# A change to a kernel

A Trainium2 kernel in Tile. Each change is traced through the code before it is run; then its result is given, and at the end why.

## The inputs

From the reference program:

~~~python
D_MODEL = 1024
BATCH = 1
SEQ = 1024
DEPTH = 1
CHUNK = 64
NORM_EPS = 1e-6
BRANCH_WIDTH = D_MODEL // 2
N_BRANCH = 3
GLA_HEADS = 4
GLA_DK = BRANCH_WIDTH // GLA_HEADS
GLA_DV = BRANCH_WIDTH // GLA_HEADS
GLA_RANK = 16
GLA_GATE_NORM = 16.0
S5_GROUP_CH = 16
S5_GROUPS = BRANCH_WIDTH // S5_GROUP_CH
S5_STATE = 64
S5_WIDTH = S5_GROUPS * S5_GROUP_CH
ML_HEADS = 4
ML_DH = BRANCH_WIDTH // ML_HEADS
ML_CONV = 4
D_FF = 2816
FFN_CONV = 3
GLA_QK = GLA_HEADS * GLA_DK
GLA_V = GLA_HEADS * GLA_DV
ML_W = ML_HEADS * ML_DH
IN_SPLITS = (GLA_QK, GLA_QK, GLA_V, GLA_RANK, GLA_V, S5_WIDTH,
             ML_W, ML_W, ML_W, ML_HEADS, ML_HEADS, ML_W, N_BRANCH * D_MODEL)
D_IN = sum(IN_SPLITS)
SPLIT_POINTS = tuple(int(v) for v in np.cumsum(IN_SPLITS)[:-1])
kernel_name = "hybrid_gla_s5_mlstm_convffn"
~~~

The reference program's inputs, by name, type and shape:

~~~text
x: float32 [1, 1024, 1024]
norm_mix_pre: float32 [1, 1024]
norm_mix_post: float32 [1, 1024]
norm_ffn_pre: float32 [1, 1024]
norm_ffn_post: float32 [1, 1024]
w_in: float32 [1, 1024, 7704]
gla_w_gk: float32 [1, 16, 512]
gla_b_gk: float32 [1, 512]
gla_norm: float32 [1, 128]
gla_w_proj: float32 [1, 512, 1024]
s5_a_re: float32 [1, 32, 64]
s5_a_im: float32 [1, 32, 64]
s5_log_dt: float32 [1, 32]
s5_b_re: float32 [1, 32, 64, 16]
s5_b_im: float32 [1, 32, 64, 16]
s5_c_re: float32 [1, 32, 16, 64]
s5_c_im: float32 [1, 32, 16, 64]
s5_d: float32 [1, 32, 16]
s5_w_glu: float32 [1, 512, 512]
s5_b_glu: float32 [1, 512]
s5_w_proj: float32 [1, 512, 1024]
ml_conv_w: float32 [1, 4, 1024]
ml_conv_b: float32 [1, 1024]
ml_b_i: float32 [1, 4]
ml_b_f: float32 [1, 4]
ml_w_proj: float32 [1, 512, 1024]
w_out: float32 [1, 1024, 1024]
ffn_w_up: float32 [1, 1024, 2816]
ffn_w_gate: float32 [1, 1024, 2816]
ffn_conv_w: float32 [1, 3, 2816]
ffn_conv_b: float32 [1, 2816]
ffn_w_down: float32 [1, 2816, 1024]
~~~

## The kernel

This version passes the check below. Parts that the changes do not touch are left out, as marked.

~~~python
import math
from contextlib import ExitStack
import concourse.bass as bass
import concourse.tile as tile
from concourse import mybir
from concourse._compat import with_exitstack
from concourse.masks import make_identity
F32 = mybir.dt.float32
F32R = mybir.dt.float32r
I32 = mybir.dt.int32
AF = mybir.ActivationFunctionType
ALU = mybir.AluOpType
AX = mybir.AxisListType
PSUM = bass.MemoryType.PSUM
DRAM = bass.MemoryType.DRAM
S = 1024
D = 1024
W = 512
RAW = 1
H = 4
DH = 128
DFF = 2816
NF = DFF // 128
EPS = 1e-6
C_Q, C_K, C_V, C_LR, C_R, C_SU = 0, 512, 1024, 1536, 1552, 2064
C_MQ, C_MK, C_MV, C_MI, C_MF, C_MO, C_G = 2576, 3088, 3600, 4112, 4116, 4120, 4632
@with_exitstack
def hybrid_layer(ctx: ExitStack, tc: tile.TileContext, a, out, dbg=None):
    nc = tc.nc
    pe, dve, act, pool, sync = nc.tensor, nc.vector, nc.scalar, nc.gpsimd, nc.sync
    const = ctx.enter_context(tc.tile_pool(name="const", bufs=1))
    wpool = ctx.enter_context(tc.tile_pool(name="w", bufs=2))
    small = ctx.enter_context(tc.tile_pool(name="small", bufs=4))
    ps2 = ctx.enter_context(tc.tile_pool(name="ps2", bufs=2, space=PSUM))
    ps1 = ctx.enter_context(tc.tile_pool(name="ps1", bufs=1, space=PSUM))
    dram = ctx.enter_context(tc.tile_pool(name="dram", bufs=1, space=DRAM))
    def big():
        return ps2.tile([128, 2, 512], F32, tag="z", name="z")
    def bank(shape):
        return ps1.tile(shape, F32, tag="m", name="m", bufs=3)
    wide = [False]
    def bank2(shape):
        if wide[0]:
            return bank(shape)
        return ps1.tile(shape, F32, tag="q", name="q", bufs=1)
    ident = const.tile([128, 128], F32, name="ident")
    make_identity(nc, ident)
    neghalf = const.tile([128, 8], F32, name="neghalf")
    pool.memset(neghalf, -0.5)
    pow_ins = []
    def rstd_of(ssq, n, width):
        r = small.tile([128, n], F32, tag="rstd", name="rstd")
        pool.tensor_scalar(r, ssq, 1.0 / width, EPS, op0=ALU.mult, op1=ALU.add)
        pow_ins.append(pool.tensor_tensor(r, r, neghalf[:, 0:n], op=ALU.pow))
        return r
    def after(first, then):
        tc.add_manual_dep(then.ins, first.ins.name,
                          mybir.DependencyInfo(mybir.DependencyClass.NoSync, mybir.DependencyReason.DATA),
                          reason="order")
    chain = [False]
    tail = {}
    def ordered(eng, ins):
        if chain[0]:
            if eng in tail:
                after(tail[eng], ins)
            tail[eng] = ins
        return ins
    def split(hi, lo, src):
        return (ordered("act", act.copy(hi, src)),
                ordered("dve", dve.tensor_tensor(lo, src, hi.bitcast(F32), op=ALU.subtract)))
    def load_w(srcs, rows, cols, late=None, keep=None):
        raw = wpool.tile([128, rows, cols], F32, tag="raw", name="raw", bufs=RAW)
        hi, lo = keep or [wpool.tile([128, rows, cols], F32R, tag=q, name=q) for q in ("hi", "lo")]
        for dst, src in srcs(raw):
            sync.dma_start(dst, src)
        if late is None:
            split(hi, lo, raw)
        else:
            late.append((hi, lo, raw))
        return hi, lo
    def col_tiles(w, cols):
        n = len(cols)
        return load_w(
            lambda raw: [
                (raw[:, :, i * 128:(i + 1) * 128],
                 w[:, c:c + 128].rearrange("(k p) c -> p k c", p=128))
                for i, c in enumerate(cols)
            ],
            w.shape[0] // 128, n * 128)
    def wide_tile(w, c0, n):
        return load_w(lambda raw: [(raw, w[:, c0:c0 + n].rearrange("(k p) c -> p k c", p=128))],
                      w.shape[0] // 128, n)
    def chan_major(wt, i, xh, xl, ps=None, ns=(0, 1)):
# ... lines 94 to 98 left out
        for k in range(nk):
            for p, (l, r) in enumerate(((hi, xh), (hi, xl), (lo, xh))):
                for n in ns:
                    pe.matmul(ps[:, n, :], l[:, k, c], r(k, n),
                              start=(k == 0 and p == 0), stop=(k == nk - 1 and p == 2))
            if k == 3 and midway:
                midway[0]()
        return ps
    midway = []
    def flat(ps):
        return ps.rearrange("p a b -> p (a b)")
    GSTD = 2
    RATE = 0.5
    v_dram = [dram.tile([8, 128, W], F32, name=f"v{b}") for b in range(2)]
    su_dram = dram.tile([8, 128, W], F32, name="su")
    y_dram = [dram.tile([128, S], F32, name=f"y{j}") for j in range(4)]
    o_dram = [[dram.tile([128, S], F32, name=f"o{b}_{j}") for j in range(H)] for b in range(3)]
    x1_dram = [dram.tile([128, D], F32, name=f"x1_{i}") for i in range(8)]
    ustack, phase1 = ExitStack(), ExitStack()
    up = ustack.enter_context(tc.tile_pool(name="u", bufs=1, reuse_waits="tile"))
    uk = [tuple(up.tile([128, 4, S], F32R, name=f"u{kh}{q}") for q in "hl") for kh in range(2)]
    evp = phase1.enter_context(tc.tile_pool(name="ev", bufs=2))
    s5p = phase1.enter_context(tc.tile_pool(name="s5", bufs=1))
    mc = phase1.enter_context(tc.tile_pool(name="mc", bufs=1))
    gp = phase1.enter_context(tc.tile_pool(name="g", bufs=14))
    def g(shape, dt=F32):
        return gp.tile(shape, dt, tag="g", name="g")
    def q4(shape):
        return s5p.tile(shape, F32, tag="q4", name="q4", bufs=9)
    def u_hi(k, n):
        return uk[k // 4][0][:, k % 4, n * 512:(n + 1) * 512]
    def u_lo(k, n):
        return uk[k // 4][1][:, k % 4, n * 512:(n + 1) * 512]
    w_in = a["w_in"][0]
    def transpose_split(src, hi_of, lo_of, first=None):
        for hf in range(2):
            ps = bank([128, 4, 128])
            for k in range(4):
                ins = pe.transpose(ps[:, k, :], src[:, (hf * 4 + k) * 128:(hf * 4 + k + 1) * 128], ident)
                if first is not None:
                    after(first, ins)
            split(hi_of(hf), lo_of(hf), ps)
    def tok_mm(wt, i, lhs, put, c0):
        hi, lo = wt
        ps = big()[:, 0, 0:hi.shape[2]]
        for k in range(8):
            for p, (l, r) in enumerate(((0, hi), (1, hi), (0, lo))):
                pe.matmul(ps, lhs(l, k, i), r[:, k, :],
                          start=(k == 0 and p == 0), stop=(k == 7 and p == 2))
        put(i, c0, ps)
    def tok_lhs(l, k, i):
        return uk[k // 4][l][:, k % 4, i * 128:(i + 1) * 128]
    def su_lhs(l, k, j):
        return uk[k // 4][l][:, k % 4, j::8]
    def put_dram(dst):
        def put(i, c0, ps):
            n = min(ps.shape[1], W - c0)
            t = evp.tile([128, n], F32, tag="ev", name="ev")
            ordered("act", act.copy(t, ps[:, 0:n]))
            sync.dma_start(dst[i, :, c0:c0 + n], t)
            if n < ps.shape[1]:
                ordered("act", act.copy(lif[:, i, :], ps[:, n:]))
        return put
    lif = mc.tile([128, 8, 24], F32, name="lif")
    VN = 268
    def load_x(i):
        xt = g([128, D])
        for hf in range(2):
            c = slice(hf * 512, (hf + 1) * 512)
            sync.dma_start(xt[:, c], a["x"][0, i * 128:(i + 1) * 128, c])
        return xt
    ones = mc.tile([128, 128], F32, name="ones")
# ... lines 171 to 180 left out
    for hf in range(2):
        ps = bank([128, 512])
        pe.matmul(ps, ones[0:1, :], grow[:, hf * 512:(hf + 1) * 512], start=True, stop=True)
        dve.tensor_copy(gain[:, hf * 512:(hf + 1) * 512], ps)
    xns = []
    def norm(i):
        if 0 < i < 5:
            xts.append(load_x(i + 3))
        xn = g([128, D])
        ssq = small.tile([128, 1], F32, tag="ssq", name="ssq")
        ordered("act", act.activation(xn, xts[i], AF.Square, accum_out=ssq))
        r = rstd_of(ssq, 1, D)
        ordered("dve", dve.scalar_tensor_tensor(out=xn, in0=xts[i], scalar=r[:, 0:1], in1=gain,
                                                op0=ALU.mult, op1=ALU.mult))
        xns.append(xn)
    def chunks(w, ks):
        hi, lo, raw = w
        for k in ks:
            split(hi[:, k:k + 2, :], lo[:, k:k + 2, :], raw[:, k:k + 2, :])
    chain[0] = True
    norm(0)
    chunks(late[0], (0,))
# ... lines 203 to 213 left out
            if i in (1, 2):
                chunks(late[1], (i * 4 - 4, i * 4 - 2))
            tok_mm(vw[0], i, tok_lhs, put_dram(v_dram[0]), 0)
        if i >= 2:
            tok_mm(vw[1], i - 2, tok_lhs, put_dram(v_dram[0]), VN)
    chain[0] = False
    triu = mc.tile([128, 128], F32, name="triu")
    pool.affine_select(triu, ones, pattern=[[1, 128]], compare_op=ALU.is_ge, fill=0.0,
                       base=0, channel_multiplier=-1)
    sgn = mc.tile([128, 1], F32, name="sgn")
    pool.memset(sgn[0:64], 1.0)
    pool.memset(sgn[64:128], -1.0)
    sgnpi = mc.tile([128, 1], F32, name="sgnpi")
    twopi = 2.0 * math.pi * (1.0 - 2.0 ** -22)
    pool.memset(sgnpi[0:64], twopi)
    pool.memset(sgnpi[64:128], -twopi)
    rows = g([64, 128])
    pool.memset(rows, 0.0)
    sync.dma_start(rows[0:32], a["ml_conv_w"][0].rearrange("t (j p) -> (t j) p", p=128))
    sync.dma_start(rows[32:40], a["ml_conv_b"][0].rearrange("(j p) -> j p", p=128))
    sync.dma_start(rows[40:44], a["gla_b_gk"][0].rearrange("(j p) -> j p", p=128))
    sync.dma_start(rows[44:48], a["s5_b_glu"][0].rearrange("(j p) -> j p", p=128))
    sync.dma_start(rows[48:49], a["gla_norm"])
    ps = bank([128, 64])
    pe.transpose(ps, rows, ident[0:64, 0:64])
    cols = mc.tile([128, 64], F32, name="cols")
    dve.tensor_copy(cols, ps)
    ngk = mc.tile([128, 4], F32, name="ngk")
    dve.tensor_scalar(ngk, ps[:, 40:44], -1.0, None, op0=ALU.mult)
    half = const.tile([128, 8], F32, name="half")
    dve.tensor_scalar(half, ps[:, 44:52], 0.5, None, op0=ALU.mult)
    frow = g([88, 128])
    sync.dma_start(frow[0:66], a["ffn_conv_w"][0].rearrange("t (j p) -> (t j) p", p=128))
    sync.dma_start(frow[66:88], a["ffn_conv_b"][0].rearrange("(j p) -> j p", p=128))
    ps = bank([128, 88])
    pe.transpose(ps, frow, ident[0:88, 0:88])
    fcol = const.tile([128, 88], F32, name="fcol")
    dve.tensor_copy(fcol, ps)
    cmask = mc.tile([128, S], mybir.dt.bfloat16, name="cmask")
    pool.memset(cmask, 1.0)
    pool.memset(cmask.rearrange("p (c l) -> p c l", l=64)[:, :, 0:1], 0.0)
    pmask = g([128, 128])
    pool.tensor_copy(pmask, triu)
    pool.memset(pmask[0:64, 64:128], 0.0)
    imask = mc.tile([128, 1, 128], I32, name="imask")
    dve.tensor_copy(imask[:, 0, :], pmask)
    scz_t = g([128, 2, 4, 128])
    pool.memset(scz_t, 0.0)
    lrx = g([128, S], F32R)
    pool.memset(lrx.bitcast(F32), 0.0)
    for e in range(2):
        ps = bank([16, 4, 128])
        for q in range(4):
            pe.transpose(ps[:, q, :], lif[:, e * 4 + q, 0:16], ident)
        t = slice(e * 512, (e + 1) * 512)
        z = ps.rearrange("p a b -> p (a b)")
        act.copy(lrx[0:16, t], z)
        act.copy(lrx[64:80, t], z)
        dve.tensor_tensor(lrx[32:48, t], z, lrx[0:16, t].bitcast(F32), op=ALU.subtract)
    wgr = g([128, W])
    pool.memset(wgr, 0.0)
    for o in (0, 32, 64):
        sync.dma_start(wgr[o:o + 16, :], a["gla_w_gk"][0])
    wg = mc.tile([128, W], F32R, name="wg")
    wgl = g([128, W], F32R)
    split(wg, wgl, wgr)
    dve.tensor_copy(wg[64:96, :], wgl[64:96, :].bitcast(F32))
    def gla_gates(h):
        ps = big()
        for n in range(2):
            pe.matmul(ps[:, n, :], wg[:, h * 128:(h + 1) * 128], lrx[:, n * 512:(n + 1) * 512],
                      start=True, stop=True)
        z = flat(ps)
        bias = cols[:, 40 + h:41 + h]
        ax, mn, b = g([128, S]), g([128, S]), g([128, S])
        dve.tensor_scalar(mn, z, bias, 0.0, op0=ALU.add, op1=ALU.min)
        dve.scalar_tensor_tensor(out=ax, in0=mn, scalar=2.0, in1=z, op0=ALU.mult, op1=ALU.subtract)
        act.activation(ax, ax, AF.Exp, bias=ngk[:, h:h + 1])
        act.activation(ax, ax, AF.Ln, bias=1.0)
        dve.tensor_tensor(mn, mn, ax, op=ALU.subtract)
        dve.tensor_tensor_scan(b, cmask, mn, 0.0, op0=ALU.mult, op1=ALU.add)
        b3 = b.rearrange("p (c l) -> p c l", l=64)
        dve.tensor_tensor(mn.rearrange("p (c l) -> p c l", l=64),
                          b3[:, :, 63:64].to_broadcast([128, 16, 64]), b3, op=ALU.subtract)
        act.activation(ax, b, AF.Exp, scale=1.0 / 16)
        dec = small.tile([128, 16], F32, tag="dec", name="dec")
        act.copy(dec, ax[:, 63::64])
        act.activation(b, b, AF.Exp, scale=-1.0 / 16)
        act.activation(mn, mn, AF.Exp, scale=1.0 / 16)
        return ax, b, mn, dec
    def silu2(ps):
        t = g([128, S])
        act.activation(t, flat(ps), AF.Tanh, scale=0.5)
        dve.scalar_tensor_tensor(out=t, in0=t, scalar=1.0, in1=flat(ps), op0=ALU.add, op1=ALU.mult)
        return t
    def gla_inner(h, E, r2):
        qd, ki, kd, dec = E
        vt = g([128, 8, 128])
        sync.dma_start(vt, v_dram[0][:, :, h * 128:(h + 1) * 128].rearrange("i p e -> p i e"))
        kt = g([128, 8, 128])
        for hf in range(2):
            ps = bank([128, 4, 128])
            for q in range(4):
                pr = hf * 4 + q
                pe.transpose(ps[:, q, :], kd[:, pr * 128:(pr + 1) * 128], ident)
            act.copy(kt[:, hf * 4:hf * 4 + 4, :], ps)
        for hf in range(2):
            ps = bank([128, 4, 128])
            for q in range(4):
                t = slice((hf * 4 + q) * 128, (hf * 4 + q + 1) * 128)
                pe.matmul(ps[:, q, :], ki[:, t], qd[:, t], start=True, stop=True)
            dve.copy_predicated(scz_t[:, hf], imask.to_broadcast([128, 4, 128]), ps)
        yield
        st = [g([128, 8, 128]) for _ in range(2)]
        pool.memset(st[0][:, 0, :], 0.0)
        for c in range(15):
            pr, p0 = c // 2, (c % 2) * 64
            if c % 4 == 0:
                kv = bank([128, 4, 128])
            pe.matmul(kv[:, c % 4, :], kt[p0:p0 + 64, pr, :], vt[p0:p0 + 64, pr, :],
                      start=True, stop=True)
            dve.scalar_tensor_tensor(
                out=st[(c + 1) // 8][:, (c + 1) % 8, :], in0=st[c // 8][:, c % 8, :],
                scalar=dec[:, c:c + 1], in1=kv[:, c % 4, :], op0=ALU.mult, op1=ALU.add)
        os_ = [g([128, 2, 4, 128]) for _ in range(2)]
        for hf in range(2):
            pa = bank([128, 4, 128])
            for q in range(4):
                pe.matmul(pa[:, q, :], scz_t[:, hf, q, :], vt[:, hf * 4 + q, :], start=True, stop=True)
            act.copy(os_[hf][:, 0], pa)
        yield
        yield
        for hf in range(2):
            oo, sq = os_[hf][:, 0], os_[hf][:, 1]
            pb = bank([128, 4, 128])
            for q in range(4):
                for e in range(2):
                    c = (hf * 4 + q) * 2 + e
                    pe.matmul(pb[e * 64:(e + 1) * 64, q, :], qd[:, c * 64:(c + 1) * 64],
                              st[c // 8][:, c % 8, :], start=True, stop=True)
            dve.tensor_tensor(oo, oo, pb, op=ALU.add)
            pool.tensor_tensor(sq, oo, oo, op=ALU.mult)
            ssq = small.tile([128, 4], F32, tag="ssq4", name="ssq4")
            dve.tensor_reduce(ssq, sq, axis=AX.X, op=ALU.add)
            rs = rstd_of(ssq, 4, DH)
            dve.tensor_tensor(oo, oo, rs.unsqueeze(2).to_broadcast([128, 4, 128]), op=ALU.mult)
        yield
        yield
        for hf in range(2):
            po = bank([128, 4, 128])
            for q in range(4):
                pe.transpose(po[:, q, :], os_[hf][:, 0, q, :], ident)
            t = slice(hf * 512, (hf + 1) * 512)
            dve.scalar_tensor_tensor(out=r2[0][:, t], in0=po.rearrange("p a b -> p (a b)"),
                                     scalar=half[:, 4:5], in1=r2[0][:, t], op0=ALU.mult, op1=ALU.mult)
        sync.dma_start(o_dram[0][h], r2[0])
    bi = mc.tile([128, 4], F32, name="bi")
    sync.dma_start(bi, a["ml_b_i"][0:1, :].broadcast_to([128, 4]))
    bf = mc.tile([128, 4], F32, name="bf")
    sync.dma_start(bf, a["ml_b_f"][0:1, :].broadcast_to([128, 4]))
    def mt(name, shape=(128, 4, 8)):
        return mc.tile(list(shape), F32, name=name)
    def f32c(t):
        return t.rearrange("p h j -> p (h j)")
    c_dram = dram.tile([32, 128], F32, name="c_dram")
    aa, s_in, enm, kwx, scx = mt("aa"), mt("s_in"), mt("enm"), mt("kwx"), mt("scx")
    kscale = 0.25 * DH ** -0.5
    def ml_gates():
        pack = g([128, 1032])
        free = [0]
        def mt(name, shape=(128, 4, 8)):
            n = math.prod(shape[1:])
            t = pack[0:shape[0], free[0]:free[0] + n]
            free[0] += n
            if len(shape) == 2:
                return t
            d = "abc"[:len(shape) - 1]
            return t.rearrange(f"p ({' '.join(d)}) -> p {' '.join(d)}", **{c: m for c, m in zip(d, shape[1:])})
        ig, xf, lf, e1 = mt("ig"), mt("xf"), mt("lf"), mt("e1")
        for dst, b_, o in ((ig, bi, 16), (xf, bf, 20)):
            dve.tensor_tensor(dst.rearrange("p h j -> p j h"), lif[:, :, o:o + 4],
                              b_.unsqueeze(1).to_broadcast([128, 8, 4]), op=ALU.add)
        dve.scalar_tensor_tensor(out=e1, in0=xf, scalar=-1.0, in1=xf, op0=ALU.mult, op1=ALU.max)
        act.activation(e1, e1, AF.Exp, scale=-1.0)
        act.activation(e1, e1, AF.Ln, bias=1.0)
        dve.tensor_scalar(lf, xf, 0.0, None, op0=ALU.min)
        dve.tensor_tensor(lf, lf, e1, op=ALU.subtract)
        yield
        ps = bank([128, 32])
        pe.matmul(ps, triu, f32c(lf), start=True, stop=True)
        bb = mt("bb")
        dve.tensor_copy(f32c(bb), ps)
        dve.tensor_tensor(aa, ig, bb, op=ALU.subtract)
        ps = bank([1, 32])
        pe.matmul(ps, ones[:, 0:1], f32c(lf), start=True, stop=True)
        blr = mt("blr", (1, 4, 8))
        dve.tensor_copy(f32c(blr), ps)
        yield
        ps = bank([32, 128])
        pe.transpose(ps, f32c(aa), ident)
        rowt = mt("rowt", (32, 3, 128))
        at, cm, ct = rowt[:, 0, :], rowt[:, 1, :], rowt[:, 2, :]
        dve.tensor_copy(at, ps)
        dve.tensor_tensor_scan(cm, ones[0:32, :], at, -3.0e38, op0=ALU.mult, op1=ALU.max)
        yield
        ps = bank([1, 32])
        pe.matmul(ps, cm[:, 127:128], ident[0:32, 0:32], start=True, stop=True)
        cmr = mt("cmr", (1, 4, 8))
        dve.tensor_copy(f32c(cmr), ps)
        d0 = mt("d0", (1, 4, 8))
        pool.memset(d0[:, :, 0:1], -3.0e38)
        dve.tensor_copy(d0[:, :, 1:8], blr[:, :, 0:7])
        dve.tensor_scalar(cmr[:, :, 0:1], cmr[:, :, 0:1], 0.0, None, op0=ALU.max)
        mcr = mt("mcr", (1, 2, 4, 8))
        dve.tensor_tensor_scan(f32c(mcr[:, 1]), f32c(d0), f32c(cmr), 0.0, op0=ALU.add, op1=ALU.max)
        pool.memset(mcr[:, 0, :, 0:1], 0.0)
        dve.tensor_tensor(mcr[:, 0, :, 1:8], mcr[:, 1, :, 0:7], blr[:, :, 0:7], op=ALU.add)
        yield
        ps = bank([32, 1])
        pe.matmul(ps, f32c(mcr[:, 0]), ones[0:1, 0:1], start=True, stop=True)
        mcol = mt("mcol", (32, 1))
        dve.tensor_copy(mcol, ps)
        dve.tensor_scalar(ct, cm, mcol[:, 0:1], None, op0=ALU.max)
        sync.dma_start(c_dram, ct)
        ps = bank([128, 2, 32])
        pe.matmul(ps, ones[0:1, :], mcr.rearrange("p a h j -> p (a h j)"), start=True, stop=True)
        mb = mt("mb", (128, 2, 32))
        dve.tensor_copy(mb, ps)
        yield
        ps = bank([128, 32])
        pe.transpose(ps, ct, ident[0:32, 0:32])
        ctk = mt("ctk")
        dve.tensor_copy(f32c(ctk), ps)
        dve.tensor_tensor(f32c(s_in), mb[:, 0, :], f32c(ctk), op=ALU.subtract)
        act.activation(s_in, s_in, AF.Exp)
        dve.tensor_tensor(enm, bb, ctk, op=ALU.add)
        act.activation(enm, enm, AF.Exp, scale=-1.0)
        dve.tensor_tensor(f32c(kwx), f32c(aa), mb[:, 1, :], op=ALU.subtract)
        act.activation(kwx, kwx, AF.Exp)
# ... lines 453 to 455 left out
    def conv_silu2(ps, j):
        z = flat(ps)
        acc, t = g([128, S]), g([128, S])
        act.activation(acc, z, AF.Identity, scale=cols[:, 24 + j:25 + j], bias=cols[:, 32 + j:33 + j])
        for k in range(1, 4):
            dve.scalar_tensor_tensor(out=acc[:, k:], in0=z[:, 0:S - k],
                                     scalar=cols[:, (3 - k) * 8 + j:(3 - k) * 8 + j + 1],
                                     in1=acc[:, k:], op0=ALU.mult, op1=ALU.add)
        act.activation(t, acc, AF.Tanh, scale=0.5)
        dve.scalar_tensor_tensor(out=t, in0=t, scalar=1.0, in1=acc, op0=ALU.add, op1=ALU.mult)
        return t
    def ml_weights(h):
        wm = g([128, 8, 128])
        sync.dma_start(wm, c_dram[h * 8:(h + 1) * 8, :].unsqueeze(0).broadcast_to([128, 8, 128]))
        for j in range(8):
            act.activation(wm[:, j, :], wm[:, j, :], AF.Exp, scale=-1.0, bias=aa[:, h, j:j + 1])
        pool.affine_select(wm, wm, pattern=[[0, 8], [1, 128]], compare_op=ALU.is_ge, fill=0.0,
                           base=0, channel_multiplier=-1)
        return wm
    def ml_inner(h, wm, qm, km, tm):
# ... lines 476 to 479 left out
        for e in range(2):
            ps = bank([128, 4, 128])
            for q in range(4):
                j = e * 4 + q
# ... lines 484 to 486 left out
        for e in range(2):
            ps = bank([128, 4, 128])
            for q in range(4):
                t = slice((e * 4 + q) * 128, (e * 4 + q + 1) * 128)
                pe.matmul(ps[:, q, :], km[:, t], qm[:, t], start=True, stop=True)
            dve.scalar_tensor_tensor(out=wm[:, e * 4:e * 4 + 4, :], in0=ps, scalar=kscale,
                                     in1=wm[:, e * 4:e * 4 + 4, :], op0=ALU.mult, op1=ALU.mult)
        yield
        st = g([128, 8, 129])
        pool.memset(st[:, 0, :], 0.0)
        for j in range(7):
            if j % 3 == 0:
                kv = bank([128, 3, 129])
            pe.matmul(kv[:, j % 3, :], kw[:, j, :], vx[:, j, :], start=True, stop=True)
            dve.scalar_tensor_tensor(out=st[:, j + 1, :], in0=st[:, j, :], scalar=scx[:, h, j:j + 1],
                                     in1=kv[:, j % 3, :], op0=ALU.mult, op1=ALU.add)
        yield
        nn = g([128, 8, 129])
        for j0, n in ((0, 3), (3, 3), (6, 2)):
            pa, pb = bank([128, 3, 129]), bank([128, 3, 129])
            for q in range(n):
                j = j0 + q
                pe.matmul(pb[:, q, :], qm[:, j * 128:(j + 1) * 128], st[:, j, :], start=True, stop=True)
                pe.matmul(pa[:, q, :], wm[:, j, :], vx[:, j, :], start=True, stop=True)
            dst = nn[:, j0:j0 + n, :]
            dve.tensor_tensor(dst, pb[:, 0:n, :],
                              s_in[:, h, j0:j0 + n].unsqueeze(2).to_broadcast([128, n, 129]), op=ALU.mult)
            dve.tensor_tensor(dst, dst, pa[:, 0:n, :], op=ALU.add)
        rd = small.tile([128, 8], F32, tag="rd", name="rd")
# ... lines 516 to 523 left out
        for e in range(2):
            po = bank([128, 4, 128])
            for q in range(4):
                pe.transpose(po[:, q, :], hd[:, e * 4 + q, :], ident)
# ... lines 528 to 531 left out
    def mul(o, x, y):
        pool.tensor_tensor(o, x, y, op=ALU.mult)
    def add(o, x, y):
        pool.tensor_tensor(o, x, y, op=ALU.add)
    def sub(o, x, y):
        pool.tensor_tensor(o, x, y, op=ALU.subtract)
    ptab = s5p.tile([128, 18, 32], F32, name="ptab")
    gtab = s5p.tile([128, 16, 32], F32, name="gtab")
    pr_t, pi_t = ptab[:, 0:9, :], ptab[:, 9:18, :]
    g_r, g_i = gtab[:, 0:8, :], gtab[:, 8:16, :]
    r8, t_hi, t_lo = (s5p.tile([128, 32], F32, name=n) for n in ("r8", "t_hi", "t_lo"))
    drow = s5p.tile([16, 32], F32, name="drow")
    iob = s5p.tile([128, 1, 128], F32, name="iob")
    magic = 1.5 * 2.0 ** 23
    def s5_base():
# ... lines 547 to 554 left out
        io = pool.iota(iob, pattern=[[0, 1], [1, 128]], base=0, channel_multiplier=0,
                  allow_small_or_imprecise_dtypes=True)
        after(last_a, io)
        ps = bank2([128, 2, 32])
# ... lines 559 to 563 left out
        after(last_a, pool.tensor_tensor(mg, ldt, a_re, op=ALU.mult))
# ... lines 565 to 581 left out
        sub(t_lo, t1, t_hi)
        dve.tensor_scalar(th, th, 3.1415925, -3.1415925, op0=ALU.min, op1=ALU.max)
        act.activation(sn, th, AF.Sin)
        act.activation(cs, th, AF.Sin, scale=0.5)
# ... lines 586 to 605 left out
        def cmul(o_r, o_i, x_r, x_i, y_r, y_i, n):
            mul(o_r, x_r, y_r)
            mul(tp[:, 0:n, :], x_i, y_i)
            sub(o_r, o_r, tp[:, 0:n, :])
            mul(o_i, x_r, y_i)
            mul(tp[:, 0:n, :], x_i, y_r)
            add(o_i, o_i, tp[:, 0:n, :])
# ... lines 613 to 623 left out
    def s5_set(s):
        gs = slice(s * 4, s * 4 + 4)
        full = [128, 4, 8, 16]
        sq_ = [128, 4, 128]
        c0 = (s % 2) * 64
        def over_j(t):
            return t.unsqueeze(2).to_broadcast(full)
        def over_h(t):
            return t.rearrange("p n g -> p g n").unsqueeze(3).to_broadcast(full)
        bst = s5p.tile([128, 2, 4, 16], F32, tag="bst", name="bst", bufs=1)
        for i, nm, p0 in ((0, "s5_b_re", 0), (0, "s5_b_im", 64), (1, "s5_b_im", 0), (1, "s5_b_re", 64)):
            sync.dma_start(bst[p0:p0 + 64, i], a[nm][0, gs].rearrange("g p h -> p g h"))
        cl = s5p.tile([64, 3, 64], F32, tag="cl", name="cl", bufs=1)
        for i, nm in ((0, "s5_c_re"), (1, "s5_c_im"), (2, "s5_c_re")):
# ... lines 638 to 649 left out
        c01 = s5p.tile([128, 2, 4, 16], F32, tag="c01", name="c01", bufs=1)
# ... lines 651 to 659 left out
        for q in range(4):
            pe.transpose(ps[:, q, :], ba[:, q].rearrange("p j h -> p (j h)"), ident)
        act.copy(bv, ps)
        ps = bank2(sq_)
        for q in range(4):
            pe.transpose(ps[:, q, :], zr_[:, q].rearrange("p j h -> p (j h)"), ident)
        act.copy(ut, ps)
        kt = s5p.tile([16, 4, 15, 16], F32, tag="kt", name="kt", bufs=1)
        pool.memset(kt[:, :, 0:7, :], 0.0)
        ps = bank2([16, 4, 128])
        for q in range(4):
            pe.matmul(ps[:, q, 0:16], ba[:, q, 0, :], c01[:, 0, q, :], start=True, stop=True)
            pe.matmul(ps[:, q, 16:128], ba[:, q, 0, :],
                      ca[:, q, 0:7, :].rearrange("p n h -> p (n h)"), start=True, stop=True)
        act.copy(kt[:, :, 7:15, :], ps.rearrange("p q (n h) -> p q n h", h=16))
        dd = s5p.tile([16, 4, 16], F32, tag="dd", name="dd", bufs=1)
        pool.tensor_tensor(dd, ident[0:16, 0:16].unsqueeze(1).to_broadcast([16, 4, 16]),
                           drow[:, gs].unsqueeze(2).to_broadcast([16, 4, 16]), op=ALU.mult)
        pool.tensor_tensor(kt[:, :, 7, :], kt[:, :, 7, :], dd, op=ALU.add)
        tt = q4(sq_)
        for j in range(8):
            sync.dma_start(tt[j * 16:(j + 1) * 16], kt[:, :, j:j + 8, :].rearrange("p q n h -> p q (n h)"))
        ph, pl, pk = q4(sq_), q4(sq_), q4(sq_)
        mul(ph, iob.to_broadcast(sq_), t_hi[:, gs].unsqueeze(2).to_broadcast(sq_))
# ... lines 684 to 698 left out
        for q in range(4):
            pe.matmul(ps[:, q, :], bv[:, q, :], ut[:, q, :], start=True, stop=True)
        act.copy(vv, ps)
        act.copy(ww[0:64], ps[64:128])
        act.copy(ww[64:128], ps[0:64])
        w1, w2, t1, xx = q4(sq_), q4(sq_), q4(sq_), q4([128, 4, 129])
        pool.memset(xx[:, :, 0:1], 0.0)
        def vtt(o, x, y, op):
            dve.tensor_tensor(o, x, y, op=op)
# ... lines 708 to 722 left out
        if s % 2 == 0:
            ysp.append(s5p.tile([128, 8, 128], F32, tag="ys", name="ys", bufs=1))
        ys = ysp[-1]
        dst = ys[:, :, c0:c0 + 64].rearrange("p j (g h) -> p g j h", h=16)
        ps = bank2(sq_)
        for q in range(4):
            pe.matmul(ps[:, q, :], ut[:, q, :], tt[:, q, :], start=True, stop=True)
        act.copy(dst, ps.rearrange("p q (j h) -> p q j h", h=16))
        ps = bank2(sq_)
        for q in range(4):
            pe.matmul(ps[:, q, :], xx[:, q, 0:128], ca[:, q].rearrange("p n h -> p (n h)"),
                      start=True, stop=True)
        dve.tensor_tensor(dst, dst, ps.rearrange("p q (j h) -> p q j h", h=16), op=ALU.add)
        if s % 2 == 0:
# ... lines 737 to 746 left out
    def s5_all():
        s5_base()
        yield
        for s in range(8):
            while s // 4 not in su_done:
                yield
            yield from s5_set(s)
            yield
    running = []
    credit = [0.0]
    def advance():
        step([gen for gen in running])
    def extra():
        credit[0] += RATE
        if credit[0] >= 1.0 and s5 in running:
            credit[0] -= 1.0
            step([s5])
    def step(gens):
        for gen in gens:
            try:
                next(gen)
            except StopIteration:
                running.remove(gen)
    def pump(n):
        for _ in range(n):
            advance()
    def su_half(hf, mid=None):
        wt = wide_tile(w_in, C_SU + hf * 256, 256)
        for i in range(8):
            tok_mm(wt, i, su_lhs, put_dram(su_dram), hf * 256)
            if i % 4 == 3:
                advance()
            if i == 1 and mid:
                mid()
        su_done.append(hf)
# ... lines 782 to 786 left out
    E = gates0[0]
# ... lines 788 to 792 left out
    for h in range(H):
        wt = nxt.pop(0) if nxt else col_tiles(w_in, [C_K + h * 128, C_Q + h * 128])
        pk = flat(chan_major(wt, 0, u_hi, u_lo))
        advance()
# ... lines 797 to 807 left out
        E = gla_gates(h + 1) if h + 1 < H else None
# ... lines 809 to 817 left out
    for h in range(H):
        wt = nxt.pop(0) if nxt else col_tiles(w_in, [C_MK + h * 128, C_MQ + h * 128])
        wm = ml_weights(h)
        ps = chan_major(wt, 0, u_hi, u_lo)
# ... lines 822 to 836 left out
    m_dram = dram.tile([8, 128, 6, 128], F32, name="m")
    gate_dram = [[dram.tile([128, S], F32, name=f"gate{b}{j}") for j in range(8)] for b in range(3)]
    pend = []
    def flush():
        while pend:
            pend.pop(0)()
    def merge(t):
        return t.rearrange("p a b -> p (a b)")
    def f32v(t):
        return t.bitcast(F32)
    def strassen(stack, base, spare):
        tpl = stack.enter_context(tc.tile_pool(name="st", bufs=1, reuse_waits="tile"))
        xp = stack.enter_context(tc.tile_pool(name="sx", bufs=1, reuse_waits="tile"))
        tp = stack.enter_context(tc.tile_pool(name="sc", bufs=2, reuse_waits="tile"))
        ut = [tuple(tpl.tile([128, 4, 512], F32R, name=f"t{i}{q}") for q in "hl") for i in range(4)]
        def combos(k):
            e = xp.tile([128, 3, 512], F32, tag="xh", name="xh")
            d = xp.tile([128, 3, 512], F32, tag="xl", name="xl")
            def whole(dst, kh, n):
                hi, lo = base(kh, n)
                dve.tensor_tensor(dst, f32v(hi)[:, k, :], f32v(lo)[:, k, :], op=ALU.add)
# ... lines 858 to 867 left out
        def prep(raw, swap):
            ah = wpool.tile([128, 4, 512], F32R, tag="hi", name="hi")
            al = wpool.tile([128, 4, 512], F32R, tag="lo", name="lo")
            if swap:
                bh, bl = spare
            else:
                bh = xp.tile([128, 3, 512], F32R, tag="xh", name="xh")
                bl = xp.tile([128, 3, 512], F32R, tag="xl", name="xl")
# ... lines 876 to 886 left out
        def prod(ps, w, i, b):
            (hi, lo), (bh, bl) = w, b
            for k in range(4):
                c = slice(k * 128, (k + 1) * 128)
                for p, (l, r) in enumerate(((hi, bh), (hi, bl), (lo, bh))):
                    pe.matmul(ps, l[:, i, c], r[:, k, :], start=(k == 0 and p == 0), stop=(k == 3 and p == 2))
            return ps
        def plus(o, x, y):
            return dve.tensor_tensor(o, x, y, op=ALU.add)
        def run(w):
            wa, wb = w
            za, zb = big(), big()
            u = tp.tile([128, S], F32, tag="u", name="u")
            gt = tp.tile([128, S], F32, tag="gt", name="gt")
            u0, u1, g0, g1 = u[:, 0:512], u[:, 512:], gt[:, 0:512], gt[:, 512:]
            p1, p2 = prod(za[:, 0, :], wa, 0, base(0, 0)), prod(za[:, 1, :], wa, 1, base(1, 0))
            act.copy(g0, p1)
            plus(u0, g0, p2)
            p6, p5 = prod(zb[:, 0, :], wa, 3, ut[1]), prod(zb[:, 1, :], wb, 0, ut[0])
            mark = plus(g0, g0, p6)
            plus(u1, g0, p5)
            plus(g0, g0, prod(bank([128, 512]), wb, 1, ut[2]))
            mark2 = plus(g1, g0, p5)
            mark3 = plus(u1, u1, prod(bank([128, 512]), wb, 2, base(1, 1)))
            plus(g0, g0, prod(bank([128, 512]), wa, 2, ut[3]))
            return u, gt, (mark, mark3), mark2
        return combos, prep, run, tp
    def gate_raw(b, jj):
        c0 = C_G + b * D + jj * 256
        raw = wpool.tile([128, 2, 8, 128], F32, tag="raw", name="raw", bufs=RAW)
        for i in range(2):
            sync.dma_start(raw[:, i], w_in[:, c0 + i * 128:c0 + (i + 1) * 128].rearrange("(k p) c -> p k c", p=128))
        return raw
    def prep_std(raw):
        hi = wpool.tile([128, 2, 8, 128], F32R, tag="hi", name="hi")
        lo = wpool.tile([128, 2, 8, 128], F32R, tag="lo", name="lo")
        for i in range(2):
            split(hi[:, i], lo[:, i], raw[:, i])
        return hi, lo
    def std(w, e, ns=(0, 1), ps=None):
        return chan_major((w[0][:, e], w[1][:, e]), 0, xs[0], xs[1], ps, ns)
    def put_gate(dst, t, src):
        ins = act.activation(t, src, AF.Tanh, scale=0.5)
        sync.dma_start(dst, t)
        return ins
# ... lines 932 to 934 left out
    gpairs = [(b, jj) for b in order for jj in range(4)]
    wide[0] = True
    w = prep_std(gate_raw(*gpairs[0]))
    while running:
# ... lines 939 to 948 left out
    def u_base(kh, n):
        return tuple(t[:, :, n * 512:(n + 1) * 512] for t in uk[kh])
    combos, prep, run, tp = strassen(gstack, u_base, None)
    done = 0
    while gpairs:
        b, jj = gpairs.pop(0)
        nw = None
        if gpairs:
            raw = gate_raw(*gpairs[0])
            nw = prep_std(raw) if done < 2 * GSTD else prep(raw, False)
        if isinstance(w[0], tuple):
            u, gt, _, last_add = run(w)
            srcs = dsts = (u, gt)
        else:
            srcs = [flat(std(w, e)) for e in range(2)]
            dsts = [tp.tile([128, S], F32, tag=t, name=t) for t in ("u", "gt")]
        for e in range(2):
            last_tanh = put_gate(gate_dram[b][jj * 2 + e], dsts[e], srcs[e])
        w = nw
        for k in range(done, min(4, done + 2)):
            combos(k)
        done += 2
# ... lines 971 to 973 left out
    kp = ctx.enter_context(tc.tile_pool(name="k", bufs=1, reuse_waits="tile"))
    op = pstack.enter_context(tc.tile_pool(name="o", bufs=8, reuse_waits="tile"))
    op2 = pstack.enter_context(tc.tile_pool(name="o2", bufs=4, reuse_waits="tile"))
    ohl = [pstack.enter_context(tc.tile_pool(name=f"oh{i}", bufs=8, reuse_waits="tile")) for i in range(3)]
    mg = pstack.enter_context(tc.tile_pool(name="mg", bufs=1, reuse_waits="tile"))
    def halves(j, src, sc, where, first=False):
        th_, tl = (ohl[where].tile([128, S], F32R, tag="ohl", name="ohl") for _ in range(2))
        ins = ordered("act", act.mul(th_, src, sc))
        if first:
            after(ins, last_tanh)
        ins = ordered("dve", dve.scalar_tensor_tensor(out=tl, in0=src, scalar=sc, in1=th_.bitcast(F32),
                                                      op0=ALU.mult, op1=ALU.subtract))
        if first:
            after(ins, last_add)
        return th_, tl
    def staged(src, eng=sync):
        t = op.tile([128, S], F32, tag="or", name="or", bufs=4)
        eng.dma_start(t, src)
        return t
    def load_o(srcs, where, eng=sync):
        ts = [staged(src, eng) for src in srcs]
        return [halves(j, ts[j], 1.0, where, eng is pool and j < 2) for j in range(H)]
    def half_of(xs_, q):
        return lambda k, n: xs_[k][q][:, n * 512:(n + 1) * 512]
    def glu(ys):
        ws = wide_tile(a["s5_w_glu"][0], 0, 512)
        outs = []
        for j in range(4):
            ps = chan_major(ws, j, half_of(ys, 0), half_of(ys, 1))
            t = op2.tile([128, S], F32, tag="pt", name="pt")
            act.activation(t, flat(ps), AF.Tanh, scale=0.5, bias=half[:, j:j + 1])
            y = staged(y_dram[j])
            o = op.tile([128, S], F32, tag="or", name="or", bufs=4)
# ... lines 1007 to 1012 left out
    def load_wo(nh, kh, where=wpool, stage=None):
        raws = []
        for k in range(0, 4, 2):
            r0 = (kh * 4 + k) * 128
            if stage:
                raw = stage.tile([128, 2, 512], F32, tag="x1", name="raw")
            elif k == 0:
                both = wpool.tile([128, 4, 512], F32, tag="raw", name="raw", bufs=RAW)
                raw = both[:, 0:2]
            else:
                raw = both[:, 2:4]
            sync.dma_start(raw, a["w_out"][0, r0:r0 + 256, nh * 512:(nh + 1) * 512]
                           .rearrange("(k p) c -> p k c", p=128))
            raws.append(raw)
        hi, lo = (where.tile([128, 4, 512], F32R, **(dict(tag=q, name=q) if where is wpool else dict(name=f"wo{q}{kh}")))
# ... lines 1028 to 1031 left out
    m67 = kp.tile([128, 2, S], F32, tag="k", name="m67")
    merged = [mg.tile([128, S], F32, name=f"mg{j}") for j in range(6)] + [m67[:, j, :] for j in range(2)]
    def project(b, os_):
# ... lines 1035 to 1038 left out
        for j in range(8):
# ... lines 1040 to 1043 left out
            t = op2.tile([128, S], F32, tag="pt", name="pt")
            sync.dma_start(t, gate_dram[b][j])
            ps = chan_major(ws, j % 4, half_of(os_, 0), half_of(os_, 1))
            dst = merged[j] if b == 0 else t
            dve.scalar_tensor_tensor(out=dst, in0=t, scalar=1.0, in1=flat(ps), op0=ALU.add, op1=ALU.mult)
            if b == 2:
                dve.tensor_tensor(merged[j], merged[j], t, op=ALU.add)
            elif b == 1:
                last_m[:] = [dve.tensor_tensor(t if j < 6 else merged[j], merged[j], t, op=ALU.add)]
                if j < 6:
                    sync.dma_start(m_dram[:, :, j, :].rearrange("i p t -> p i t"),
# ... lines 1055 to 1057 left out
    tail.clear()
    chain[0] = True
    ys = load_o(y_dram, 0, pool)
    chain[0] = False
# ... lines 1062 to 1069 left out
    u2p = ffn1.enter_context(tc.tile_pool(name="u2", bufs=1, reuse_waits="tile"))
    ub = {(kh, n): tuple(u2p.tile([128, 4, 512], F32R, name=f"u2{kh}{n}{q}") for q in "hl")
          for kh in range(2) for n in range(2)}
    with tc.tile_pool(name="dt", bufs=2, reuse_waits="tile") as dt, tc.tile_pool(name="dx", bufs=2, reuse_waits="tile") as dx, tc.tile_pool(name="dy", bufs=2, reuse_waits="tile") as dy, tc.tile_pool(name="wo", bufs=1, reuse_waits="tile") as wop:
        ms = {}
        def load_m(i):
            mr = dt.tile([128, 6, 128], F32, tag="mr", name="mr")
            mh, ml = (dt.tile([128, 8, 128], F32R, tag=q, name=q) for q in ("mh", "ml"))
            ms[i] = mh, ml, big()
            sync.dma_start(mr, m_dram[i])
            return split_m(i, slice(0, 6), mr)
        def split_m(i, ks, src):
            mh, ml, _ = ms[i]
            return (act.mul(mh[:, ks, :], src, 0.5),
                    dve.scalar_tensor_tensor(out=ml[:, ks, :], in0=src, scalar=0.5,
                                             in1=mh[:, ks, :].bitcast(F32), op0=ALU.mult, op1=ALU.subtract))
        def split_last(i):
            return split_m(i, slice(6, 8), m67[:, :, i * 128:(i + 1) * 128])
        def out_mm(i, nh, ks):
            mh, ml, ps = ms[i]
            for k in ks:
                hi, lo = wo[nh, k // 4]
                for p, (l, r) in enumerate(((mh, hi), (ml, hi), (mh, lo))):
                    ins = pe.matmul(ps[:, nh, :], l[:, k, :], r[:, k % 4, :],
                                    start=(k == 0 and p == 0), stop=(k == 7 and p == 2))
            return ins
        for i in range(2):
# ... lines 1097 to 1110 left out
        gpost = wop.tile([128, D], F32, name="gpost")
        sync.dma_start(gpost, a["norm_mix_post"][0:1, :].broadcast_to([128, D]))
        gpre = wop.tile([128, D], F32, name="gpre")
        sync.dma_start(gpre, a["norm_ffn_pre"][0:1, :].broadcast_to([128, D]))
        for i in range(8):
            ts = slice(i * 128, (i + 1) * 128)
            if i < 2:
                out_mm(i, 0, (6, 7))
            else:
                load_m(i)
                split_last(i)
# ... lines 1122 to 1125 left out
            x1 = dx.tile([128, D], F32, tag="x1", name="x1")
            xr = dy.tile([128, D], F32, tag="xr", name="xr")
            sync.dma_start(xr, a["x"][0, ts, :])
            ssq = small.tile([128, 1], F32, tag="ssq", name="ssq")
# ... lines 1130 to 1134 left out
            def post(first=None, x1=x1, xr=xr, ts=ts):
                ssq = small.tile([128, 1], F32, tag="ssq", name="ssq")
                act.activation(xr, x1, AF.Square, accum_out=ssq)
                r = rstd_of(ssq, 1, D)
                dve.scalar_tensor_tensor(out=xr, in0=x1, scalar=r[:, 0:1], in1=gpre, op0=ALU.mult, op1=ALU.mult)
                n, c = ts.start // 512, slice(ts.start % 512, ts.start % 512 + 128)
                transpose_split(xr, lambda hf: ub[hf, n][0][:, :, c],
                                lambda hf: ub[hf, n][1][:, :, c], first)
            pend.append(post)
        flush()
    def v_hi(k, n):
        return ub[k // 4, n][0][:, k % 4, :]
    def v_lo(k, n):
        return ub[k // 4, n][1][:, k % 4, :]
    w_up, w_gt, w_dn = a["ffn_w_up"][0], a["ffn_w_gate"][0], a["ffn_w_down"][0]
    h_dram = [dram.tile([128, S], F32, name=f"h{f}") for f in range(NF)]
    NSTD = 3
    xs = (v_hi, v_lo)
    combos, prep, run, tp = strassen(ffn1, lambda kh, n: ub[kh, n], ub[0, 1])
    def f_raw(f):
        fc = slice(f * 128, (f + 1) * 128)
        raw = wpool.tile([128, 2, 8, 128], F32, tag="raw", name="raw", bufs=RAW)
        for i, w in enumerate((w_up, w_gt)):
            sync.dma_start(raw[:, i], w[:, fc].rearrange("(k p) c -> p k c", p=128))
        return raw
    def conv(f, src):
        cv = cvs[f % 2]
        first = act.activation(cv, src, AF.Identity, scale=fcol[:, 44 + f:45 + f], bias=fcol[:, 66 + f:67 + f])
        for k in (1, 2):
            ins = dve.scalar_tensor_tensor(out=cv[:, k:], in0=src[:, 0:S - k],
                                           scalar=fcol[:, (2 - k) * 22 + f:(2 - k) * 22 + f + 1],
                                           in1=cv[:, k:], op0=ALU.mult, op1=ALU.add)
            if k == 1:
                lastc[:] = [first, ins]
        act.activation(cv, cv, AF.Gelu_apprx_tanh)
        return cv
    lastc = []
    cv2 = kp.tile([128, 2, S], F32, tag="k", name="cv")
    cvs = [cv2[:, j, :] for j in range(2)]
    def close(f, u, g_):
        cv = conv(f, u)
        dve.tensor_tensor(cv, cv, g_, op=ALU.mult)
        (pool if f == NF - 1 else sync).dma_start(h_dram[f], cv)
    w = prep_std(f_raw(0))
    done = 0
    for f in range(NF):
        nw = None
        if f + 1 < NF:
            nw = prep_std(f_raw(f + 1)) if f + 1 < NSTD else prep(f_raw(f + 1), (f + 1 - NSTD) % 2)
        if f < NSTD:
            zs = [big(), big()]
            for ns in (((0,), (1,)) if f == 0 else ((0, 1),)):
                for e in range(2):
                    std(w, e, ns, zs[e])
            close(f, flat(zs[0]), flat(zs[1]))
        else:
            u, gt, mark, _ = run(w)
            close(f, u, gt)
# ... lines 1193 to 1199 left out
    dp = ctx.enter_context(tc.tile_pool(name="dn", bufs=1, reuse_waits="tile"))
    dm = ctx.enter_context(tc.tile_pool(name="dm", bufs=1, reuse_waits="tile"))
    groups = ((0, 2), (2, 2), (4, 1), (5, 2), (7, 2), (9, 2))
    NG = len(groups)
    def block(name, of=dp):
        return [of.tile([128, n, 512], F32, name=f"{name}{k}") for k, n in groups]
    bx, a11, a12, by, a21 = (block(n) for n in ("bx", "aa", "ab", "by", "ac"))
    a22 = block("ad", dm)
    gfin = kp.tile([128, 2, S], F32, tag="k", name="gfin")[:, 0, :]
    acc = [dm.tile([128, 512], F32, name=f"acc{t}") for t in range(4)]
    c11 = [dm.tile([128, 512], F32, name=f"c11{t}") for t in range(4)]
# ... lines 1211 to 1214 left out
    ssqs = [[dm.tile([128, 2], F32, name=f"ss{m}{t}") for t in range(4)] for m in range(2)]
    def load_h(dst, th, kh, g, eng):
        k0, n = groups[g]
        for e in range(n):
            eng.dma_start(dst[g][:, e], h_dram[kh * 11 + k0 + e][:, th * 512:(th + 1) * 512])
    def load_d(dst, kh, nh, g):
        k0, n = groups[g]
        r0 = (kh * 11 + k0) * 128
        sync.dma_start(dst[g], w_dn[r0:r0 + n * 128, nh * 512:(nh + 1) * 512].rearrange("(k p) c -> p k c", p=128))
    def load_step(s):
        m, g = divmod(s, NG)
        if m == 0:
            load_h(a11, 0, 0, g, pool if g == 0 else sync)
            load_d(bx, 0, 0, g)
        elif m == 1:
# ... lines 1230 to 1243 left out
    def slots(s):
        return [t[s % NG] for t in (bx, by, a11, a12, a21, a22)]
# ... lines 1246 to 1260 left out
    def in_turn(ins):
        if "pool" in tail:
            after(tail["pool"], ins)
        tail["pool"] = ins
    def prep_step(s):
# ... lines 1266 to 1269 left out
        hi = wpool.tile([128, 4, 512], F32R, tag="hi", name="hi")
        lo = wpool.tile([128, 4, 512], F32R, tag="lo", name="lo")
# ... lines 1272 to 1282 left out
    def down_mm(ps, hi, lo, n, t, first=False, last=False):
        c = slice(t * 128, (t + 1) * 128)
        for e in range(n):
            for i, (l, r) in enumerate(((hi, hi), (lo, hi), (hi, lo))):
                pe.matmul(ps, l[:, e, c], r[:, 2 + e, :], start=(first and e + i == 0),
                          stop=(last and e == n - 1 and i == 2))
    def vadd(o, x, y):
        return dve.tensor_tensor(o, x, y, op=ALU.add)
    def vsub(o, x, y):
        return dve.tensor_tensor(o, x, y, op=ALU.subtract)
    def weigh(src, ssq, c, dst=None):
        act.activation(scr, src, AF.Square, accum_out=ssq[:, c:c + 1])
        return dve.tensor_tensor(src if dst is None else dst, src, gfin[:, c * 512:(c + 1) * 512], op=ALU.mult)
    def load_x1(half_, t):
        sync.dma_start(x1b[t], x1_dram[half_ * 4 + t].rearrange("p (c n) -> p c n", c=2))
    def weigh_first(src, ssq, c):
        ins = weigh(src, ssq, c)
        pool.tensor_scalar(ssq[:, c:c + 1], ssq[:, c:c + 1], 1.0 / D, EPS, op0=ALU.mult, op1=ALU.add)
        return ins
    def finish(half_, t, parts):
        ssq = ssqs[half_][t]
        new = 1 - half_
        r = small.tile([128, 1], F32, tag="ssq", name="rfin")
# ... lines 1306 to 1308 left out
        def rest():
            for c in (new, half_):
                src, x1 = parts[c], x1b[t][:, c, :]
                if c == half_ == 1 and t < LAST:
                    act.mul(src, src, r[:, 0:1])
                    ordered("pool", pool.tensor_tensor(src, src, x1, op=ALU.add))
                else:
                    ordered("dve", dve.scalar_tensor_tensor(out=src, in0=src, scalar=r[:, 0:1], in1=x1,
                                                            op0=ALU.mult, op1=ALU.add))
                sync.dma_start(out[0, rows, c * 512:(c + 1) * 512], src)
        return rest
    def collect(m, t, ps):
        if m == 0:
            act.copy(acc[t], ps)
        elif m == 1:
            vadd(c11[t], acc[t], ps)
        elif m == 2:
            act.copy(p5[t], ps)
        elif m == 3:
            weigh_first(c11[t], ssqs[0][t], 0)
# ... lines 1329 to 1334 left out
        elif m == 5:
# ... lines 1336 to 1338 left out
            load_x1(1, t)
        else:
            ordered("dve", vsub(acc[t], acc[t], ps))
            ordered("dve", weigh(acc[t], ssqs[1][t], 0, c11[t]))
            return finish(1, t, (c11[t], p5[t]))
    NS = 7 * NG
    COLLECT = 1
    LAST = 1
# ... lines 1347 to 1350 left out
    for m in range(7):
        if m % 2:
            za, zb = big(), big()
            pss = [za[:, 0, :], za[:, 1, :], zb[:, 0, :], zb[:, 1, :]]
        else:
            pss = [bank2([128, 512])] + [bank([128, 512]) for _ in range(3)]
        for g in range(NG):
            s = m * NG + g
            if s + 1 < NS:
                queue.append(prep_step(s + 1))
                if s + 1 + NG < NS:
                    load_step(s + 1 + NG)
                if m == 4 and g == NG - 1:
                    for t in range(4):
                        load_x1(0, t)
            if s + 2 < NS:
                combine(s + 2)
            for _ in range(min(COLLECT, len(pend))):
                collect(*pend.pop(0))
            if m == 6 and g == NG - 2:
                break
            step_w = queue.pop(0)
# ... lines 1373 to 1376 left out
    tail.clear()
    chain[0] = True
    rest = None
    for t in range(4):
        for i in range(2):
            down_mm(pss[t], *queue[i], t, last=(i == 1))
        this = collect(6, t, pss[t])
# ... lines 1384 to 1387 left out
_INS = ['x', 'norm_mix_pre', 'norm_mix_post', 'norm_ffn_pre', 'norm_ffn_post', 'w_in',
# ... lines 1389 to 1393 left out
_OUTS = [((1, 1024, 1024), 'float32')]
def kernel(**inputs):
# ... lines 1396 to 1402 left out
    for name in _INS:
        a = _np.ascontiguousarray(inputs[name])
        arrays[f"in_{name}_dram"] = a
        args[name] = nc.dram_tensor(f"in_{name}_dram", a.shape, _mybir.dt.from_np(a.dtype), kind="ExternalInput").ap()
    outs = []
    for i, (shape, dtype) in enumerate(_OUTS):
        dt = _mybir.dt.from_np(_np.dtype(dtype))
        outs.append(nc.dram_tensor(f"out_{i}_dram", shape, dt, kind="ExternalOutput").ap())
# ... lines 1411 to 1415 left out
~~~

## The check

Each version is built for the chip and then run in the instruction-level simulator with its race detector on. The run must end, and the outputs must be finite and agree with the reference within bounds. A version can fail by a data race, a semaphore race, a deadlock, NaN or inf, wrong values, a read of memory that it has not written, or a refusal by the build. The simulator fills memory that was never written with NaN and refuses most reads of bytes that still belong to an earlier tile. Tile gives a tile its slot at its first write; tiles of one tag take their slots in the order in which the code first writes them, while other ready work may be reordered; a deadlock over slots is found when the kernel is built. The race detector takes semaphore waits and drains, with what follows from them, as order. Queue order serves between TensorE's matmuls and transposes, except in the row-tile case below; on another engine it does not order a compute instruction's write after an earlier compute instruction's read, whatever the distance. It also counts as data races, when nothing orders them, two engines on one PSUM bank and 32-partition quadrant, reads included; two matmuls from different row tiles of one tiling mode into one bank and quadrant; and two Pool instructions in which different Q7 cores both read or both write the same 16 partitions, the cores being counted from each operand's start partition. A wait on an engine's compute instruction covers its earlier compute instructions. Most reads of SBUF or PSUM bytes last written under another tensor's name are refused, padding included.

## Change 1, to the kernel above

~~~diff
--- before.py
+++ after.py
@@ -326,15 +326,18 @@
         yield
         st = [g([128, 8, 128]) for _ in range(2)]
         pool.memset(st[0][:, 0, :], 0.0)
-        for c in range(15):
-            pr, p0 = c // 2, (c % 2) * 64
-            if c % 4 == 0:
-                kv = bank([128, 4, 128])
-            pe.matmul(kv[:, c % 4, :], kt[p0:p0 + 64, pr, :], vt[p0:p0 + 64, pr, :],
-                      start=True, stop=True)
-            dve.scalar_tensor_tensor(
-                out=st[(c + 1) // 8][:, (c + 1) % 8, :], in0=st[c // 8][:, c % 8, :],
-                scalar=dec[:, c:c + 1], in1=kv[:, c % 4, :], op0=ALU.mult, op1=ALU.add)
+        for c0, n in ((0, 3), (3, 4), (7, 4), (11, 4)):
+            kv = bank([128, 4, 128])
+            for c in range(c0, c0 + n):
+                pr, p0 = c // 2, (c % 2) * 64
+                pe.matmul(kv[:, c - c0, :], kt[p0:p0 + 64, pr, :], vt[p0:p0 + 64, pr, :],
+                          start=True, stop=True)
+            to = st[(c0 + 1) // 8][:, (c0 + 1) % 8:(c0 + 1) % 8 + n, :]
+            act.copy(to, kv[:, 0:n, :])
+            for c in range(c0, c0 + n):
+                dve.scalar_tensor_tensor(
+                    out=to[:, c - c0, :], in0=st[c // 8][:, c % 8, :],
+                    scalar=dec[:, c:c + 1], in1=to[:, c - c0, :], op0=ALU.mult, op1=ALU.add)
         os_ = [g([128, 2, 4, 128]) for _ in range(2)]
         for hf in range(2):
             pa = bank([128, 4, 128])
~~~

### Trace

1. The diff has one hunk, in `gla_inner`.
- The loop over `c` in 0..14 becomes four groups `(0,3), (3,4), (7,4), (11,4)`.
- Each group takes one `kv = bank([128, 4, 128])` (pool `ps1`, tag "m", `bufs=3`) and issues its matmuls first, into column `c - c0`.
- A new `act.copy(to, kv[:, 0:n, :])` moves the products into `st` (tag "g").
- The `dve.scalar_tensor_tensor` now reads `in1=to[:, c - c0, :]` from SBUF instead of `kv`, and writes in place.

2. Indices of `to`. Does each slice stay inside one `st` tile of shape `[128, 8, 128]`?
- c0=0, n=3: `st[0][:, 1:4]`, states 1..3.
- c0=3, n=4: `st[0][:, 4:8]`, states 4..7.
- c0=7, n=4: (7+1)//8=1, 8%8=0, so `st[1][:, 0:4]`, states 8..11.
- c0=11, n=4: 12//8=1, 12%8=4, so `st[1][:, 4:8]`, states 12..15.

No slice crosses a tile edge. The groups cover c = 0..14, 3+4+4+4 = 15 trips as before. `to[:, c - c0, :]` is state c+1, the old `st[(c + 1) // 8][:, (c + 1) % 8, :]`.

3. Values. Is every read written first, and is the recurrence kept?
- c=0: `in0=st[0][:, 0, :]`, written by `pool.memset(st[0][:, 0, :], 0.0)`. `in1` is state 1, holding kv of chunk 0 from the copy.
- c=3: `in0=st[0][:, 3]`, finished by trip c=2.
- c=7: `in0=st[0][:, 7]`, finished by trip c=6, with output `st[1][:, 0]`.
- c=14: `in0=st[1][:, 6]`, output `st[1][:, 7]`.

The result is `state[c]*dec[c] + kv[c]`, all fp32. In group 0 the copy reads `kv[:, 0:3, :]` only, so the unwritten fourth column block is never read. The arithmetic is unchanged.

4. Legality of the new operands. `act.copy` reads PSUM and writes SBUF in fp32, which ScalarE may do. The vector instruction now has two SBUF inputs and an SBUF pointer scalar `dec[:, c:c + 1]`. The Trainium skill, VectorE: DVE Perf Modes, warns that two SBUF inputs starting in different quadrants can hang and that the back end refuses differing start partitions. Here `in0`, `in1` and `dec` all span 128 partitions from partition 0, so both conditions are avoided. `out` and `in1` are the identical pattern, not a partial overlap.

5. Slots and space. The old loop took a bank at c = 0, 4, 8, 12, four tiles, and the new one also takes four. Each is 512 fp32 = 2048 bytes, one bank. A `kv` tile is now released once `act.copy` has read it. That copy overwrites states that nothing has yet read, so it waits only on its matmuls and on the slot of `st`. The first write of `st[1]` moves from the vector instruction at c=7 to the copy of group c0=7. It still falls after `st[0]`'s memset and before `os_`. While it waits for a "g" slot it holds one "m" bank, as the old vector instruction did. No new slot cycle appears.

6. Accumulation flags. Every matmul has `start=True, stop=True`. A later start clears the written-bits of the bank, not the data, and nothing accumulates. Earlier column blocks stay readable for the copy.

7. Row tiles of the matmuls. The operands are `kt[p0:p0 + 64, pr, :]` and `vt[p0:p0 + 64, pr, :]` with `p0 = (c % 2) * 64`. The contraction is 64 rows, starting at partition 0 for even c and 64 for odd c. The Trainium skill, TensorE: Matmul & The Clock Gate, states that the row tile position follows the start partition of the operands, and that matmuls in distinct row groups run concurrently. The output `kv[:, c - c0, :]` spans all 128 partitions, so all four quadrants of the bank.
- Group 0: c=0 row 0 into columns 0..127, c=1 row 64 into 128..255, c=2 row 0 into 256..383, one bank.
- Group c0=3: rows 64, 0, 64, 0, one bank.
- Group c0=11: c=11..14, rows 64, 0, 64, 0, one bank.

Neighbouring matmuls are therefore different row tiles, both 64 rows by 128 columns, writing the same bank and quadrants.

8. What separated them before? In the old loop the order per trip was matmul c, then the vector read `in1=kv[:, c % 4, :]`, then matmul c+1 into the same tile. Tile serializes any pair of two engines on one bank within a tensor. So the vector read waited for matmul c, and matmul c+1 waited for that read. That chain put a semaphore wait between every two matmuls sharing a bank, and at c%4==0 a fresh tile began. This accounts for the old version passing with alternating `p0`.

9. What separates them now? The inner loop `for c in range(c0, c0 + n)` holds only `pe.matmul`. The first non-TensorE access to `kv` is `act.copy`, after all n matmuls. Between two TensorE instructions on one tile Tile gives queue order only, and the check does not accept queue order across row tiles of one tiling mode in one bank and quadrant. Could another wait supply the order? Matmul c=1 depends on `kt` (from `act.copy(kt...)`) and `vt` (from the DMA), and both producers precede matmul c=0. A wait on them says nothing about c=0 completing. `chain[0]` is false here, and the matmul is not passed through `ordered` or `after`. Start and end in program order do not prevent overlap in time. The Trainium skill, PSUM — Partial Sum Buffer, states that different row tiles must not reach one bank at once and that software has to synchronise them. Matmuls c=0 and c=1 of the first head form an unordered pair on one bank and quadrant.

10. Remaining places. The later matmuls `pb[e * 64:(e + 1) * 64, q, :]` read `st`, written under the same tile names, and their text is unchanged. The ScalarE write followed by the VectorE read-and-write of `to` is a tracked SBUF dependency. The lines that start `gla_inner` as a generator are left out, and nothing is assumed about them. No `yield` lies inside the changed loop, so other generators trace nothing into these tiles.

11. Weighing. Indices, values, operand rules, space and slot order all close. The one fault is structural: adjacent matmuls from row tiles 0 and 64 write into one `kv` bank, with the intervening vector read removed. It recurs in all four groups and all four heads, and it is first met at c=0, c=1 for h=0. It does not depend on the schedule, unless an unrelated wait happens to cover each of the 11 adjacent pairs per head, which is implausible. Wrong sums would only follow from it. The forecast is a data race reported as a PSUM bank conflict between row tiles.

Verdict before the run: it fails with a data race (chance of passing: 5 in 100).

### Result

The version failed with a data race.

~~~text
PsumBankConflict: PSUM bank conflict (core 0): PE WRITE(m_1984) and the earlier PE WRITE(m_1984) both use PSUM bank 4, partitions 0-31, and nothing orders them: the earlier instruction is PE instruction #1102 and engine PE is only synchronized with PE instructions through #1072. PSUM collision: two Tensor Engine matmuls from different row tiles (stationary operands at SBUF partitions 0 and 64, tiling mode 64x128) write the same PSUM bank quadrant (partitions 0-127 and 0-127) without ordering. The PE array runs different row tiles of one tiling mode concurrently; on trn2 this is NRT error 1004 (PSUM_COLLISION) at 4 or more fp32 columns per matmul and silently wrong sums at 1-2 columns.
Prior Instruction I-1985 :  PE Matmult wait:S[DMAHW7_49]>=224 out=[dt.float32@m_1984_set:[[512, 128], [1, 128]]] in=[dt.float32@g_1807_set:[[1024, 64], [1, 128]], dt.float32@g_1809_set:[[1024, 64], [1, 128]]] start_tensor_calc=True stop_tensor_calc=True tile_size=(64, 128) tile_position=(0, 0) 
Current Instruction I-1986 :  PE Matmult out=[dt.float32@m_1984_set+128:[[512, 128], [1, 128]]] in=[dt.float32@g_1807_set+65536:[[1024, 64], [1, 128]], dt.float32@g_1809_set+65536:[[1024, 64], [1, 128]]] start_tensor_calc=True stop_tensor_calc=True tile_size=(64, 128) tile_position=(64, 0) 
~~~

## Trying a fix

Step 9 found it. I-1985 is matmul `c=0` (tile_position 0) and I-1986 is `c=1` (64, output +128), both into m_1984, bank 4. PE #1102 has only PE through #1072 ordered. Each bank needs one `p0`, so each parity gets its own `kv`.

~~~diff
--- before.py
+++ after.py
@@ -328,11 +328,13 @@
         pool.memset(st[0][:, 0, :], 0.0)
         for c0, n in ((0, 3), (3, 4), (7, 4), (11, 4)):
-            kv = bank([128, 4, 128])
-            for c in range(c0, c0 + n):
-                pr, p0 = c // 2, (c % 2) * 64
-                pe.matmul(kv[:, c - c0, :], kt[p0:p0 + 64, pr, :], vt[p0:p0 + 64, pr, :],
-                          start=True, stop=True)
             to = st[(c0 + 1) // 8][:, (c0 + 1) % 8:(c0 + 1) % 8 + n, :]
-            act.copy(to, kv[:, 0:n, :])
+            for e in range(2):
+                cs = range(c0 + e, c0 + n, 2)
+                kv = bank([128, 4, 128])
+                for i, c in enumerate(cs):
+                    pr, p0 = c // 2, (c % 2) * 64
+                    pe.matmul(kv[:, i, :], kt[p0:p0 + 64, pr, :], vt[p0:p0 + 64, pr, :],
+                              start=True, stop=True)
+                act.copy(to[:, e::2, :], kv[:, 0:len(cs), :])
             for c in range(c0, c0 + n):
                 dve.scalar_tensor_tensor(
~~~

Each `kv` now sees one row tile, so queue order serves. A reused slot waits for the `act.copy` that drained it. Eight "m" tiles per head replace four, but each is released by its own copy before a later one must have it, so three slots suffice. The copies fill 2+1 or 2+2 states, exactly the blocks written. The remaining risk is the stepped slice `e::2` on `to`, or a slot order that left-out lines upset; both look small. Chance of passing: 91 in 100.

The patched version passed the check.

The pass confirms that the patch cures the fault, with the values and slot order sound; it was not run on a chip. "Each bank needs one `p0`" is too strong: both may share a bank if a wait orders them. The limit #1072 belongs to the later matmul, I-1986: PE #1102 is the earlier one, I-1985, and lies beyond what I-1986 is ordered after. The batching stays, but two copies a group replace one, and in each group the products of its first chunk's parity are formed before those of the other parity: even chunks first in group 0, odd chunks first in the other three. Other printed matmul groups show no alternating row tile within a bank.

## Why change 1 failed

The rule is that matmuls from different row tiles of one tiling mode may not write one bank and quadrant unordered. It comes from the message, and the PSUM page cited in step 9 agrees.

The original kernel had the same operand slices. There the vector read `in1=kv[:, c % 4, :]` stood between successive matmuls into one bank and chained them by waits.

A chip would be harmed too: at 128 columns per matmul, overlap gives error 1004 (not run).

The trace in hindsight. The forecast was right. Step 9 decided it, on the row tiles of step 7 and the lost chain of step 8; all three hold.

The message does not print the head, so the first head in steps 9 and 11 stays likely. Step 5's "waits only on its matmuls and on the slot" rested on a guess about how finely Tile tracks `st`. Step 9's "`chain[0]` is false" partly rested on left-out lines, but the matmul bypasses `ordered` anyway. The failing build accepted the operands of step 4 and the slots of step 5. The values of step 3 were not compared in the failing run; the patched version, which keeps the recurrence and state indices, agreed with the reference.

To carry over. When a change batches matmuls and moves the PSUM reader to after the batch, list the operand start partition of each matmul that shares a PSUM tile. If row tiles of one tiling mode alternate into one bank and quadrant, check whether the moved read was the only thing ordering them.
